# A change to a kernel

A Trainium2 kernel in Tile. Each change is traced through the code before it is run; then its result is given, and at the end why.

## The inputs

From the reference program:

~~~python
D_MODEL = 2048
BATCH = 1
SEQ = 256
DEPTH = 2
CHUNK = 64
Q_BLOCK = 128
N_MIXERS = 2
CONV_WIDTH = 31
N_HEADS = 16
QK_NOPE_DIM = 128
QK_ROPE_DIM = 64
V_HEAD_DIM = 128
Q_LORA_RANK = 512
KV_LORA_RANK = 512
D_FF = 4 * D_MODEL
ROPE_THETA = 10000.0
NORM_EPS = 1e-6
LN_EPS = 1e-5
N_CONV_LAYERS = (DEPTH + 1) // 2
N_MLA_LAYERS = DEPTH // 2
kernel_name = "hybrid_conformer_conv_mla_sqrelu_trunk"
_drawn_inputs = setup_inputs
def setup_inputs(seed: int = 0) -> dict:
    key = jax.random.key(seed)
    ks = iter(jax.random.split(key, 32))
    f32 = jnp.float32
    def dense(shape, fan_in):
        return jax.random.normal(next(ks), shape, f32) * (fan_in ** -0.5)
    def gain(shape):
        return 1.0 + 0.02 * jax.random.normal(next(ks), shape, f32)
    def bias(shape):
        return 0.02 * jax.random.normal(next(ks), shape, f32)
    Nc, Nm, D = N_CONV_LAYERS, N_MLA_LAYERS, D_MODEL
    x = jax.random.normal(next(ks), (BATCH, SEQ, D), f32)
    positions = jnp.broadcast_to(jnp.arange(SEQ, dtype=jnp.int32)[None, :], (BATCH, SEQ))
    return {
        "x": x,
        "positions": positions,
        "norm_mixer_g": gain((DEPTH, D)),
        "norm_mlp_g": gain((DEPTH, D)),
        "conv_w_pw1": dense((Nc, D, 2 * D), D),
        "conv_b_pw1": bias((Nc, 2 * D)),
        "conv_w_dw": dense((Nc, CONV_WIDTH, D), CONV_WIDTH),
        "conv_b_dw": bias((Nc, D)),
        "conv_ln_g": gain((Nc, D)),
        "conv_ln_b": bias((Nc, D)),
        "conv_w_pw2": dense((Nc, D, D), D),
        "conv_b_pw2": bias((Nc, D)),
        "mla_w_in": dense((Nm, D, Q_LORA_RANK + KV_LORA_RANK + QK_ROPE_DIM), D),
        "mla_q_norm_g": gain((Nm, Q_LORA_RANK)),
        "mla_kv_norm_g": gain((Nm, KV_LORA_RANK)),
        "mla_w_q_up": dense((Nm, Q_LORA_RANK, N_HEADS * (QK_NOPE_DIM + QK_ROPE_DIM)), Q_LORA_RANK),
        "mla_w_kv_up": dense((Nm, KV_LORA_RANK, N_HEADS * (QK_NOPE_DIM + V_HEAD_DIM)), KV_LORA_RANK),
        "mla_w_o": dense((Nm, N_HEADS * V_HEAD_DIM, D), N_HEADS * V_HEAD_DIM),
        "mlp_w1": dense((DEPTH, D, D_FF), D),
        "mlp_w2": dense((DEPTH, D_FF, D), D_FF),
        "final_norm_g": gain((D,)),
    }
def setup_inputs(seed=0):
    import zlib
    import numpy as np
    out = dict(_drawn_inputs(seed))
    spreads = {}
    factors = {'norm_mixer_g': 4.019,
     'conv_b_pw1': 4.105,
     'conv_ln_g': 3.94,
     'conv_ln_b': 4.626,
     'conv_b_pw2': 2.671,
     'mla_q_norm_g': 8.0,
     'mla_kv_norm_g': 8.0,
     'final_norm_g': 2.905}
    for name, (base, spread) in spreads.items():
        noise = np.random.default_rng([zlib.crc32(name.encode()), seed]).standard_normal(out[name].shape)
        drawn = base * np.exp(spread * noise) if base else spread * noise
        out[name] = __import__('jax').numpy.asarray(drawn.astype(out[name].dtype))
    for name, factor in factors.items():
        out[name] = (out[name] * factor).astype(out[name].dtype)
    return out
~~~

## The kernel

This version passes the check below. Parts that the changes do not touch are left out, as marked.

~~~python
import math
from contextlib import ExitStack
from fractions import Fraction
import concourse.bass as bass
import concourse.tile as tile
from concourse import mybir
from concourse._compat import with_exitstack
from concourse.masks import make_identity
F32 = mybir.dt.float32
F32R = mybir.dt.float32r
BF16 = mybir.dt.bfloat16
I32 = mybir.dt.int32
AF = mybir.ActivationFunctionType
ALU = mybir.AluOpType
AX = mybir.AxisListType
P = 128
D = 2048
KC = D // P
T = 2
S = T * P
FF = 4 * D
NB = 512
NNB = D // NB
W = 31
PAD = W - 1
H = 16
DN = 128
DR = 64
DV = 128
QR = 512
KR = 512
CHUNK = 64
PARTS = 4
PAD_CONST = 24
PAD_VECS = 16
PAD_SMALL = 8
PAD_RIGHT = 40
PAD_XT = 16
PAD_ASIDE = 16
PAD_KV = 48
PAD_STATS = 48
# ... lines 42 to 55 stand in the diff
LAST_ORDER = ((range(8), range(8)),) * 2
N_S, N_U, N_T = 9, 3, 3
REST_TURN = 3
N_WARM = 14
N_WARM_LN = (4, 20, 6)
TOKENS_AT = 3
EPS = 1e-6
LN_EPS = 1e-5
SCALE = (DN + DR) ** -0.5
NEG = -1.0e30
TWO_PI = 2.0 * math.pi
def two_pi_parts(n, bits=6):
    rest = Fraction("6.283185307179586476925286766559005768394338798750")
    parts, lsb = [], Fraction(1, 8)
    for _ in range(n):
        q = (rest // lsb) * lsb
        parts.append(float(q))
        rest -= q
        lsb /= 1 << bits
    return parts
PI_PARTS = two_pi_parts(9)
@with_exitstack
def trunk_kernel(
    ctx: ExitStack,
    tc: tile.TileContext,
    x: bass.AP,
    positions: bass.AP,
    norm_mixer_g: bass.AP,
    norm_mlp_g: bass.AP,
    conv_w_pw1: bass.AP,
    conv_b_pw1: bass.AP,
    conv_w_dw: bass.AP,
    conv_b_dw: bass.AP,
    conv_ln_g: bass.AP,
    conv_ln_b: bass.AP,
    conv_w_pw2: bass.AP,
    conv_b_pw2: bass.AP,
    mla_w_in: bass.AP,
    mla_q_norm_g: bass.AP,
    mla_kv_norm_g: bass.AP,
    mla_w_q_up: bass.AP,
    mla_w_kv_up: bass.AP,
    mla_w_o: bass.AP,
    mlp_w1: bass.AP,
    mlp_w2: bass.AP,
    final_norm_g: bass.AP,
    inv_freq: bass.AP,
    out: bass.AP,
):
    nc = tc.nc
    PSUM = bass.MemoryType.PSUM
    const = ctx.enter_context(tc.tile_pool(name="const", bufs=1))
    main = ctx.enter_context(tc.tile_pool(name="main", bufs=1))
    wpool = ctx.enter_context(tc.tile_pool(name="wpool", bufs=2))
    small = ctx.enter_context(tc.tile_pool(name="small", bufs=1))
    psum, psum_cx = {}, [ExitStack()]
    def repool(name, **banks):
        psum_cx[0].close()
        psum_cx[0] = ExitStack()
        psum.clear()
        for kind, n in banks.items():
            psum[kind] = psum_cx[0].enter_context(tc.tile_pool(name=kind + name, bufs=n, space=PSUM, reuse_waits="tile"))
    ctx.callback(lambda: psum_cx[0].close())
    const.tile([P, PAD_CONST], F32, name="pad_const")
    small.tile([P, PAD_SMALL], F32, tag="pad_small", name="pad_small", bufs=1)
    edge = ctx.enter_context(tc.tile_pool(name="edge", bufs=1, side="right"))
    pad_right = edge.tile([P, PAD_RIGHT], F32, name="pad_right")
    nc.gpsimd.memset(pad_right, 0.0)
    uid = [0]
    def nm(s):
        uid[0] += 1
        return f"{s}_{uid[0]}"
    def acc_tile():
        return psum["acc"].tile([P, NB], F32, tag="acc", name=nm("acc"))
    def tr_tile():
        return psum["tr"].tile([P, NB], F32, tag="tr", name=nm("tr")) if "tr" in psum else acc_tile()
    def load(srcs, nj, pool=None):
        shape = [P, nj, sum(src.shape[-1] for src in srcs)]
        if pool is None:
            raw = wpool.tile(shape, F32, tag="raw", name=nm("raw"), bufs=3)
# ... lines 136 to 142 left out
    def split_half(raw, h, eng):
        _, nj, cols = raw.shape
        js = slice(h * nj // 2, (h + 1) * nj // 2)
        hi = wpool.tile([P, nj // 2, cols], F32R, tag="hi", name=nm("hi"), bufs=WB)
        lo = wpool.tile([P, nj // 2, cols], F32R, tag="lo", name=nm("lo"), bufs=WB)
        nc.scalar.activation(hi, raw[:, js, :], AF.Copy)
# ... lines 149 to 167 left out
    def hi_part(ps, hi, scale=1.0):
        nc.scalar.activation(hi, ps, AF.Copy, scale=scale)
    def lo_part(ps, hi, lo, scale=None):
        if scale is None:
            nc.vector.tensor_tensor(lo, ps, hi.bitcast(F32), op=ALU.subtract)
        else:
            nc.vector.scalar_tensor_tensor(
                out=lo, in0=ps, scalar=scale, in1=hi.bitcast(F32), op0=ALU.mult, op1=ALU.subtract
# ... lines 176 to 255 left out
    def open_xt(name, pad=0):
        pool = right_pool(name, 1)
        xt[:] = [
            pool.tile([P, KC // NNB, 2 * S], F32R, name=nm("xt")) for _ in range(NNB)
# ... lines 260 to 268 left out
    def residual_stage(last, gain, r_scale=None):
        ssq = small.tile([P, T, NNB], F32, tag="ssq", name=nm("ssq"), bufs=2) if last else None
        def add(n, ps, t):
            sl = slice(n * NB, (n + 1) * NB)
# ... lines 273 to 279 left out
        def prepare(n, only=None):
            sl = slice(n * NB, (n + 1) * NB)
            if last:
# ... lines 283 to 285 left out
                for t in range(T) if only is None else [only]:
                    nc.scalar.activation(spare[-1](), xs[:, t, sl], AF.Square, accum_out=ssq[:, t, n : n + 1])
        return ssq, add, prepare
    def product_A(w, k_lo, nk, hi, lo, add, prepare, blocks=range(NNB), due=(), finish=None, before=None):
        due = list(due)
        for n in blocks:
# ... lines 292 to 298 left out
            for u in range(nk // 4):
                wjs.append(load_split([rows(w, k_lo + 4 * u, 4, n * NB, NB)], 4))
# ... lines 301 to 316 left out
            else:
                for t in range(T):
                    add(n, ps, t)
                due.append(n)
# ... lines 321 to 328 left out
        def __init__(self, prep, run, after=(), now=None):
# ... lines 330 to 334 left out
    def split_into(parts, src):
        nc.scalar.activation(parts[0], src, AF.Copy)
# ... lines 337 to 376 left out
    def mlp(layer, ssq, next_gain, finish=None, before=None, last_w1=None):
# ... lines 378 to 386 left out
        def up_units(hs, q, p, extra):
            held = {}
            def up_unit(b):
# ... lines 390 to 392 left out
                def chunk(h):
# ... lines 394 to 396 left out
                    def run(parts):
                        if not ps:
                            ps.append(acc_tile()[:, :S])
# ... lines 400 to 410 left out
                    def out():
# ... lines 412 to 414 left out
                        if n == 0:
                            nc.scalar.activation(aside, xh(0).bitcast(F32), AF.Copy)
# ... lines 417 to 424 left out
            def square():
                n_s[0] += 1
                v = held["u"]
                if early_s:
                    held["f"] = f = f_tile()
                    open_f.append(f)
                    nc.scalar.activation(f[:, 0:4, :].rearrange("p (b t) n -> p b (t n)", b=2), v, AF.Square)
                    held["src"], shape = f[:, 1:8, :], [P, 7, P]
                else:
                    nc.scalar.activation(v, v, AF.Square)
                    held["src"], shape = v, [P, 2, S]
                held["hl"] = [mp.tile(shape, F32R, tag="s" + c, name=nm("s" + c), bufs=N_S) for c in "hl"]
            def forms():
                if early_s:
                    f = held["f"]
                    nc.vector.tensor_tensor(
                        f[:, 4:6, :], f[:, 0:1, :].broadcast_to([P, 2, P]), f[:, 1:3, :], op=ALU.subtract
# ... lines 442 to 453 left out
        def down_units(hs, q, n2, held, final):
# ... lines 455 to 460 left out
            if last and not made_stage:
                made_stage.append(residual_stage(True, next_gain, r2))
# ... lines 463 to 467 left out
            tail = last and n2 == NNB // 2 - 1 and finish is not None
            kept, kept_uv = [], []
            def xs_add(n, src, t):
                sl = slice(n * NB, (n + 1) * NB)
# ... lines 472 to 525 left out
            def plain_unit(p):
                def chunk(k):
# ... lines 528 to 530 left out
                    def run(parts):
                        if tail and p >= NPAIR - 3:
                            if k == 0:
                                kept.append((p, parts))
# ... lines 535 to 540 left out
                    if p == NPAIR - 2 and last and n2 == NNB // 2 - 1:
# ... lines 542 to 546 left out
            def seven_unit(p, src):
# ... lines 548 to 557 left out
                def close_one():
                    while open_f:
                        todo.pop(0)()
                    kept_uv.append(mp.tile([P, 2, NB], F32, tag="W", name=nm("W"), bufs=1))
                    nc.scalar.activation(kept_uv[0][:, 0, :], banks["P1"], AF.Copy)
# ... lines 563 to 574 left out
                def place():
                    tt.append(mp.tile([P, 2, NB], F32, tag="T", name=nm("T"), bufs=N_T))
                    nc.gpsimd.dma_start(tt[0], src[:, 0:1, :].broadcast_to([P, 2, NB]))
                def join():
                    nc.gpsimd.dma_start(tt[0], src[:, 1:3, :], accum_op=ALU.add)
                places.append(place)
                joins.append(join)
                def one(raw, parts):
                    if closing:
                        sums_left.append(n2)
                    parts["one"] = hi_lo(1)
                    tt.append(mp.tile([P, 2, NB], F32, tag="V", name=nm("V"), bufs=1))
# ... lines 587 to 614 left out
            for p in order:
# ... lines 616 to 623 left out
                made.append(unit)
            return made
        with ExitStack() as cx:
            mp = cx.enter_context(tc.tile_pool(name=f"mp{layer}", bufs=1, reuse_waits="tile"))
# ... lines 628 to 631 left out
            spare.append(lambda: mp.tile([P, 2, NB], F32, tag="W", name=nm("W"), bufs=1)[:, 0, :])
            def norm():
                r = rms_rstd(ssq, NNB, D, "n")
# ... lines 635 to 665 left out
    with ExitStack() as cx:
        cv = cx.enter_context(tc.tile_pool(name="cv", bufs=1, reuse_waits="tile"))
        cv2 = cx.enter_context(tc.tile_pool(name="cv2", bufs=2, reuse_waits="tile"))
        squares_to = cv.tile([P, NB], F32, name="squares_to")
        spare.append(lambda: squares_to)
# ... lines 671 to 683 left out
        cn = cv.tile([P, T, D], F32, tag="tok", name="cn")
# ... lines 685 to 687 left out
        stats = cv.tile([P, T, KC // 2, 6], F32, name="stats")
# ... lines 689 to 697 left out
            elif n < NU + KC // 2:
                raws[n] = load([rows(conv_w_pw2[0], 2 * (n - NU), 2, 0, 2 * NB)], 2)
        def conv_half(n, h):
            if n < NU + KC // 2:
                wjs[n, h] = split_half(raws[n], h, nc.gpsimd if 0 < n + h and (n, h) < (NU + 1, 1) else nc.vector)
        def conv_split(n):
            conv_half(n, 0)
            conv_half(n, 1)
        def conv_w(n, j):
            half = raws[n].shape[1] // 2
            hi, lo = wjs[n, j // half]
            return hi[:, j % half, :], lo[:, j % half, :]
        def conv_mm(c, k0, nk=4):
            for k in range(k0, k0 + nk):
                wh, wl = conv_w(UC * c + k // 8, k % 8)
                for b in range(2):
                    bs = slice(b * P, (b + 1) * P)
                    o = pss[c][b][:, :S]
                    nc.tensor.matmul(o, wh[:, bs], xh(k), start=k == 0, stop=False)
                    nc.tensor.matmul(o, wh[:, bs], xl(k), start=False, stop=False)
                    nc.tensor.matmul(o, wl[:, bs], xh(k), start=False, stop=k == KC - 1)
        pss, ubs, pcs, cas, cts, sides, left = {}, {}, {}, {}, {}, {}, {}
        rest = lambda c: LAST_REST[c - KC + 3] if c > KC - 4 else REST[min(c, 2)]
        n_side = lambda c: LAST_SIDE[c - KC + 3] if c > KC - 4 else SIDE
        tap = lambda c, w: w_dw[:, w * KC + c : w * KC + c + 1]
        def sum_tile():
            return psum["sum"].tile([P, NB], F32, tag="sum", name=nm("sum"))
        def ca_part(c):
            if c // 2 not in cas:
                cas[c // 2] = cv2.tile([P, 2 * S], F32, tag="ca", name=nm("ca"))
            return cas[c // 2][:, c % 2 * S : (c % 2 + 1) * S]
        def glu(c):
            ub = ubs[c] = cv2.tile([P, PAD + S], F32, tag="ub", name=nm("ub"), bufs=3)
            (nc.vector if c == KC - 1 else nc.gpsimd).memset(ub[:, 0:PAD], 0.0)
            sg = cv2.tile([P, S], F32, tag="sg", name=nm("sg"), bufs=1)
            va, ga = pss.pop(c)
            nc.scalar.activation(sg, ga[:, :S], AF.Sigmoid, bias=b_pw1[:, KC + c : KC + c + 1])
            if c == KC - 1:
                nc.vector.scalar_tensor_tensor(
                    out=ub[:, PAD:], in0=va[:, :S], scalar=b_pw1[:, c : c + 1], in1=sg, op0=ALU.add, op1=ALU.mult
                )
            else:
                vb = cv2.tile([P, S], F32, tag="vb", name=nm("vb"), bufs=1)
                nc.scalar.activation(vb, va[:, :S], AF.Identity, bias=b_pw1[:, c : c + 1])
                nc.gpsimd.tensor_tensor(ub[:, PAD:], vb, sg, op=ALU.mult)
        def product(c, w):
            pr = cv2.tile([P, S], F32, tag="tp", name=nm("tp"), bufs=sum(LAST_SIDE))
            nc.scalar.activation(pr, ubs[c][:, w : w + S], AF.Copy, scale=tap(c, w))
            return pr
        def diag(c, w):
            if c == KC - 2:
                t, j = divmod(w - W + BUT_ONE_PE, 4)
                dg = cn[:, t, (KC - 4 + j) * P : (KC - 3 + j) * P]
            else:
                dg = cv2.tile([P, P], F32, tag="dg", name=nm("dg"), bufs=LAST_PE)
            nc.scalar.activation(dg, ident, AF.Copy, scale=tap(c, w))
            return dg
        dgs, last_sum, turns = [], [], {}
        but_one, but_one_sum = [], []
        def last_products(w0, w1):
            for w in range(w0, w1):
                nc.tensor.matmul(
                    last_sum[0], dgs[w], ubs[KC - 1][:, w : w + S], start=w == 0, stop=w == LAST_PE - 1
                )
        def but_one_products():
            but_one_sum.append(acc_tile()[:, :S])
            for i, dg in enumerate(but_one):
                w = W - BUT_ONE_PE + i
                nc.tensor.matmul(
                    but_one_sum[0], dg, ubs[KC - 2][:, w : w + S], start=i == 0, stop=i == BUT_ONE_PE - 1
                )
        def start_sum(c):
            w = 0
            if c < KC - 1:
                pcs[c] = sum_tile()[:, :S]
                nc.scalar.activation(
                    pcs[c], ubs[c][:, 0:S], AF.Identity, bias=b_dw[:, c : c + 1], scale=tap(c, 0)
                )
                w = 1
            else:
                pcs[c] = acc_tile()[:, :S]
                o = sum_tile()[:, :S]
                last_sum.append(o)
                last_products(0, LAST_PE // 2)
                w = LAST_PE
            n = n_side(c)
            sides[c] = [product(c, w + i) for i in range(n)]
            left[c] = list(range(w + n, W - BUT_ONE_PE if c == KC - 2 else W))
            left[c].insert(min(JOIN, len(left[c]) - 1), None)
        def side_sum(c):
            ps = sides[c]
            step = 1
            while step < len(ps):
                for i in range(0, len(ps) - step, 2 * step):
                    nc.gpsimd.tensor_tensor(ps[i], ps[i], ps[i + step], op=ALU.add)
                step *= 2
        def dve_tap(c):
            w = left[c].pop(0)
            out = pcs[c]
            if w is None:
                nc.vector.tensor_tensor(out, out, sides[c][0], op=ALU.add)
                return
            if c == KC - 1 and w == LAST_PE + n_side(c):
                nc.vector.tensor_scalar(
                    out, ubs[c][:, w : w + S], scalar1=tap(c, w), scalar2=b_dw[:, c : c + 1],
                    op0=ALU.mult, op1=ALU.add,
                )
                return
            if not left[c]:
                if c >= KC - 2:
                    half = cv2.tile([P, S], F32, tag="half", name=nm("half"), bufs=1)
                    nc.vector.scalar_tensor_tensor(
                        out=half, in0=ubs[c][:, w : w + S], scalar=tap(c, w), in1=out, op0=ALU.mult, op1=ALU.add
                    )
                    nc.vector.tensor_tensor(ca_part(c), (last_sum if c == KC - 1 else but_one_sum)[0], half, op=ALU.add)
                    return
                out = ca_part(c)
            nc.vector.scalar_tensor_tensor(
                out=out, in0=ubs[c][:, w : w + S], scalar=tap(c, w), in1=pcs[c], op0=ALU.mult, op1=ALU.add
            )
        def dve_taps(c, fill):
            n, last = 0, turns.get("last")
            lead = 0 if c in (0, KC - 1) else LEAD
            while sum(len(v) for v in left.values()) > rest(c):
                ready = [k for k in sorted(left) if left[k] and (k < c or n >= lead)]
                if not ready:
                    break
                if ready[-1] == KC - 1 and len(left[KC - 1]) == 1 and len(ready) > 1:
                    ready.pop()
                k = next((k for k in ready[:2] if k != last), None)
                if fill and (k is None or n >= FILL_AT[c == KC - 1]):
                    fill.pop(0)()
                if k is None:
                    k = ready[0]
                if c == KC - 1 and k == c and len(left[c]) == 1:
                    while fill:
                        fill.pop(0)()
                dve_tap(k)
                if c == KC - 1 and k == KC - 3 and not left[k]:
                    to_tokens(k)
                    last_products(LAST_PE // 2, LAST_PE - TOKENS_AT)
                if c == KC - 1 and k == KC - 2 and not left[k]:
                    to_tokens(k)
                    last_products(LAST_PE - TOKENS_AT, LAST_PE)
                last = turns["last"] = k
                n += 1
            while fill:
                fill.pop(0)()
        def to_tokens(c):
            if c % 2 == 0:
                cts[c // 2] = acc_tile() if c == KC - 2 else tr_tile()
            ct = cts[c // 2]
            for t in range(T):
                q = 2 * t + c % 2
                nc.tensor.transpose(
# ... lines 853 to 869 stand in the diff
        for i in range(4):
            w_rows.append(cv.tile([P, P], F32, tag="stage", name=nm("stage"), bufs=6))
            taps = conv_w_dw[0].rearrange("w (c p) -> (w c) p", p=P)[i * NW : (i + 1) * NW, :]
            nc.sync.dma_start(w_rows[i][:NW, :], taps)
        conv_load(2)
        vecs2_rows = stage_rows(cv, vec_rows2, nc.sync)
# ... lines 876 to 881 stand in the diff
            ms0 = cv.tile([P, T], F32, name="ms0")
            for h in range(2):
                hs = slice(h * D // 2, (h + 1) * D // 2)
                nc.scalar.activation(xn[:, 1, hs], xs[:, 1, hs], AF.Square, accum_out=xsq[:, h : h + 1])
            for n in range(NNB):
                nc.vector.bn_stats(xst[:, n, :], xs[:, 0, n * NB : (n + 1) * NB])
            turn((vecs, vecs_cv), vecs_rows)
            keep_warm(xs[:, 1, D - P :], N_WARM)
            nc.vector.bn_aggr(xmv, xst.rearrange("p a b -> p (a b)"))
            nc.vector.tensor_tensor(ms0[:, 0:1], xmv[:, 0:1], xmv[:, 0:1], op=ALU.mult)
            nc.vector.tensor_tensor(ms0[:, 0:1], ms0[:, 0:1], xmv[:, 1:2], op=ALU.add)
            nc.vector.tensor_scalar(
                ms0[:, 1:2], xsq[:, 0:1], scalar1=xsq[:, 1:2], scalar2=1.0 / D, op0=ALU.add, op1=ALU.mult
            )
            r0 = rsqrt(ms0, T, EPS, "n")
            def norm0(n):
                for t in range(T):
                    nc.vector.tensor_scalar(
                        xn[:, t, n * NB : (n + 1) * NB], xs[:, t, n * NB : (n + 1) * NB],
                        scalar1=r0[:, t : t + 1], scalar2=None, op0=ALU.mult,
                    )
            def turn0(n):
                for j in range(2):
                    pt = acc_tile() if n == 2 else sum_tile() if n == 1 or j == 1 else None
                    to_T(xn, 4 * n + 2 * j, xh, xl, g_mix[0], pt)
            for n in range(NNB):
                norm0(n)
            conv_half(0, 0)
            turn0(0)
            conv_half(0, 1)
            conv_load(3)
            turn0(1)
            pss[0] = [acc_tile() for _ in range(2)]
            conv_half(1, 0)
            turn0(2)
            conv_half(1, 1)
            conv_mm(0, 0)
            turn0(3)
            conv_mm(0, 4)
            conv_load(4)
            turn((vecs2_cv, vecs2), vecs2_rows)
            conv_mm(0, 8)
            pt = tr_tile()
            for i in range(4):
                nc.tensor.transpose(pt[:, i * NW : (i + 1) * NW], w_rows[i][:NW, :], ident[:NW, :NW])
            nc.vector.tensor_copy(w_dw, pt[:, : 4 * NW])
            conv_split(2)
            conv_mm(0, 12)
            for c in range(1, KC + 1):
                n = UC * c
                conv_load(n + 3)
# ... lines 933 to 940 stand in the diff
                    conv_half(n + 1, 0)
                start_sum(c - 1)
                if c < KC:
                    conv_half(n + 1, 1)
                    dve_taps(c - 1, fill)
                    conv_load(n + 4)
                    side_sum(c - 1)
                    conv_mm(c, 0, 8)
                    if c < KC - 1:
                        conv_half(n + 2, 0)
                        conv_half(n + 2, 1)
                else:
                    side_sum(c - 1)
                    conv_half(n, 0)
                    conv_half(n, 1)
                    conv_half(n + 1, 0)
                    warm(AF.Sqrt)
                    dve_taps(c - 1, fill)
                    conv_load(n + 4)
                for f in copies:
                    f()
                if c < KC:
                    conv_mm(c, 8)
                    if c > KC - 4:
                        dgs.extend(diag(KC - 1, w) for w in range(len(dgs), min(len(dgs) + 8, LAST_PE)))
                    if c == KC - 1:
                        but_one.extend(diag(KC - 2, w) for w in range(W - BUT_ONE_PE, W))
                    if c > 2:
                        to_tokens(c - 3)
# ... lines 970 to 977 stand in the diff
                nc.vector.bn_aggr(mv[:, t, :], stats[:, t, :, :].rearrange("p a b -> p (a b)"))
            rl = rsqrt(mv[:, :, 1], T, LN_EPS, "n")
            warm(AF.Silu)
            repool("m", acc=8)
            ps2 = [[acc_tile() for _ in range(T)] for _ in range(2)]
            def ln_norm(jj):
                ks = slice(2 * jj * P, (2 * jj + 2) * P)
                for t in range(T):
                    nc.vector.tensor_scalar(
                        cn[:, t, ks], cn[:, t, ks], scalar1=mv[:, t, 0:1], scalar2=rl[:, t : t + 1],
                        op0=ALU.subtract, op1=ALU.mult,
                    )
            def ln_swish(jj):
                pt = tr_tile()
                for j in range(2):
                    k = 2 * jj + j
                    for t in range(T):
                        nc.tensor.transpose(
                            pt[:, j * S + t * P : j * S + (t + 1) * P], cn[:, t, k * P : (k + 1) * P], ident
                        )
                sp = pt.rearrange("p (j n) -> p j n", j=2)
                for ks in ((0, 1), (1, 2)) if jj == 0 else ((0, 2),):
                    for j in range(*ks):
                        k = 2 * jj + j
                        nc.scalar.activation(
                            sp[:, j, :], sp[:, j, :], AF.Silu, bias=ln_b[:, k : k + 1], scale=ln_g[:, k : k + 1]
                        )
                    js, ks = slice(*ks), slice(2 * jj + ks[0], 2 * jj + ks[1])
                    nc.scalar.activation(sh[:, ks, :], sp[:, js, :], AF.Copy)
                    nc.vector.tensor_tensor(sl_[:, ks, :], sp[:, js, :], sh[:, ks, :].bitcast(F32), op=ALU.subtract)
            sh_kt = lambda k, t: sh[:, k, t * P : (t + 1) * P]
            sl_kt = lambda k, t: sl_[:, k, t * P : (t + 1) * P]
            NP = KC // 2
            for jj in range(3):
                ln_norm(jj)
            for jj in range(2):
                ln_swish(jj)
            keep_warm(ident, N_WARM_LN[2])
            for m in range(NP):
                if m + 3 < NP:
                    ln_norm(m + 3)
                if 0 < m < NP - 2:
                    ln_swish(m + 2)
                for j in range(2):
                    if m == 0 and j == 1:
                        ln_swish(2)
                    k = 2 * m + j
                    wh, wl = conv_w(NU + m, j)
                    for b in range(2):
                        bs = slice(b * NB, (b + 1) * NB)
                        for t in range(T):
                            mm3(ps2[b][t], sh_kt(k, t), sl_kt(k, t), wh[:, bs], wl[:, bs], k == 0, k == KC - 1)
                    if m == 0 and j == 0:
                        conv_half(NU + 1, 1)
                conv_split(NU + m + 2)
                conv_load(NU + m + 5)
                t, i = divmod(m, NNB)
                sl = slice(i * NB, (i + 1) * NB)
                nc.vector.tensor_tensor(xs[:, t, sl], xs[:, t, sl], b2[:, sl], op=ALU.add)
        open_xt("xt0", PAD_XT)
        ssq, add, prepare = residual_stage(True, g_mlp[0])
        for b in range(2):
            for t in range(T):
                add(b, ps2[b], t)
        product_A(conv_w_pw2[0], 0, KC, sh_kt, sl_kt, add, prepare, range(2, NNB), range(2))
    HR = DR // 2
    with tc.tile_pool(name="rt", bufs=1, reuse_waits="tile") as rt:
        pos_i = rt.tile([P, T], I32, name="pos_i")
        nc.scalar.dma_start(pos_i, positions[0].rearrange("(t p) -> p t", p=P))
        pos = rt.tile([P, T], F32, name="pos")
        nc.vector.tensor_copy(pos, pos_i)
        fr = rt.tile([P, HR], F32, name="fr")
        nc.scalar.dma_start(fr, inv_freq[0:1, :].partition_broadcast(P))
        an = rt.tile([P, T, HR], F32, name="an")
        for t in range(T):
            nc.vector.tensor_scalar(an[:, t, :], fr, scalar1=pos[:, t : t + 1], scalar2=None, op0=ALU.mult)
        MAGIC = 1.5 * 2.0**23
        BIG = 2048.0
        k1 = rt.tile([P, T, HR], F32, name="k1")
        k2 = rt.tile([P, T, HR], F32, name="k2")
# ... lines 1058 to 1094 left out
    with ExitStack() as cx:
# ... lines 1096 to 1098 left out
        spare.append(lambda: scratch)
        def rope(dst, src, t, nh, eng):
            a, b = src[:, :, 0:HR], src[:, :, HR:DR]
            cb = cos[:, t : t + 1, :].broadcast_to([P, nh, HR])
            sb = sin[:, t : t + 1, :].broadcast_to([P, nh, HR])
# ... lines 1104 to 1117 left out
        def unit(key, srcs, shape):
            pieces[key] = len(units)
            units.append((srcs, shape))
# ... lines 1121 to 1127 left out
        def q_units(g):
            hs = slice(g * HG, (g + 1) * HG)
# ... lines 1130 to 1162 left out
        def start_unit(key, h):
            n = pieces[key]
            pending.append((n + LOOK, h))
# ... lines 1166 to 1184 left out
        for t in range(T):
            row = slice(DR + t * (P - DR) // 2, DR + t * (P - DR) // 2 + 1)
            nc.vector.memset(mk[row, (t + 1) * P - CHUNK : (t + 1) * P], NEG)
            nc.vector.memset(mq[row, t * P : t * P + CHUNK], 1.0)
        nc.scalar.activation(kpB[DR:, :], mk[DR:, :], AF.Copy)
        for i in range(2):
            for j in range(HG):
                nc.scalar.activation(qpB[i][DR:, j, :], mq[DR:, :], AF.Copy)
# ... lines 1193 to 1197 left out
        def squares(src, dim):
            sq = small.tile([P, T, 1], F32, tag="sq", name=nm("sq"))
            for t in range(T):
                nc.scalar.activation(scratch, src[:, t, :dim], AF.Square, accum_out=sq[:, t, :])
# ... lines 1202 to 1215 left out
        def kv_piece(g, i, c):
# ... lines 1217 to 1223 left out
            if c < 2:
                o = po[:, :S]
                ns = slice(c * (DN + DV), c * (DN + DV) + DN)
# ... lines 1227 to 1232 left out
            else:
                t = c - 2
                ts = slice(t * P, (t + 1) * P)
# ... lines 1236 to 1240 left out
        def qn_piece(g, i):
# ... lines 1242 to 1247 left out
            ns = slice(i * DN, (i + 1) * DN)
# ... lines 1249 to 1254 left out
        def qp_piece(g, t):
# ... lines 1256 to 1258 left out
            ts = slice(t * P, (t + 1) * P)
# ... lines 1260 to 1263 left out
            nc.scalar.activation(qr, o.rearrange("p (h n) -> p h n", h=HG), AF.Copy)
# ... lines 1265 to 1267 left out
            later.append([4 if g == 0 else 3, lambda: qp_parts(qp, hl)])
# ... lines 1269 to 1280 left out
        def qp_turn(g, m):
# ... lines 1282 to 1291 left out
            hs = slice(2 * m, 2 * m + 2)
            o = pt.rearrange("p (i n) -> p i n", i=2)
            nc.scalar.activation(qpAs[g][:, hs, :], o, AF.Copy)
            nc.scalar.activation(qpB[g % 2][:DR, hs, :], o[:DR], AF.Copy)
# ... lines 1296 to 1306 left out
        def scores(h):
# ... lines 1308 to 1312 left out
            for t, at_, n in sides:
                o = ss[:, at_ : at_ + n]
                ts = slice(t * P, (t + 1) * P)
# ... lines 1316 to 1322 left out
            for t, at_, n in sides:
                nc.scalar.activation(
                    pr[:, at_ : at_ + n], ss[:, at_ : at_ + n], AF.Exp, bias=mx[:, t : t + 1], scale=SCALE,
                    accum_out=zs[:, t : t + 1],
# ... lines 1327 to 1333 left out
        def weights_turn(h):
# ... lines 1335 to 1339 left out
            nc.scalar.activation(pT, pt[:, : 3 * P], AF.Copy)
        def values(h):
            g, i = divmod(h, HG)
            pT = pTs.pop(h)
            vs = slice(i * DV, (i + 1) * DV)
# ... lines 1345 to 1352 left out
        def o_piece(k):
# ... lines 1354 to 1358 left out
            for b in range(2):
                bs = slice(b * NB, (b + 1) * NB)
                for t in range(T):
                    mm3(ps_o[b][t], oh_kt(k, t), ol_kt(k, t), wh[:, bs], wl[:, bs], k == 0, k == H - 1)
        with tc.manual_schedule():
# ... lines 1364 to 1371 left out
            for k in range(KC):
# ... lines 1373 to 1377 left out
                if k == KC - 4:
                    r = rms_rstd(ssq, NNB, D, "n")
                wh, wl = w_at(("kv", u), j)
                for t in range(T):
                    for i in range(2):
                        ns = slice(i * NKV, (i + 1) * NKV)
                        mm3(ps[t][i][:, :NKV], xh_kt(k, t), xl_kt(k, t), wh[:, ns], wl[:, ns], k == 0, k == KC - 1)
            for t in range(T):
                for i in range(2):
                    nc.scalar.activation(
                        ckv[:, t, i * NKV : (i + 1) * NKV], ps[t][i][:, :NKV], AF.Copy, scale=r[:, t : t + 1]
                    )
            ps = [acc_tile() for _ in range(T)]
            for k in range(KC):
# ... lines 1392 to 1400 left out
                if k == 3:
                    normed(ckv, KR, sq)
                    kps = []
                    for t in range(T):
# ... lines 1405 to 1410 left out
                        kps.append(hhl.rearrange("p a b -> p (a b)").bitcast(F32))
# ... lines 1412 to 1415 left out
                if k == 13:
# ... lines 1417 to 1420 left out
                    nc.scalar.activation(kpA, pt[:, :S], AF.Copy)
                    nc.scalar.activation(kpB[:DR, :], pt[:DR, S:], AF.Copy)
            cq = at.tile([P, T, QR], F32, tag="cx", name="cq")
            for t in range(T):
                nc.scalar.activation(cq[:, t, :], ps[t], AF.Copy, scale=r[:, t : t + 1])
            sq = squares(cq, QR)
            gp.append(right_pool("gp", 2))
# ... lines 1428 to 1488 left out
        product_A(mla_w_o[0], 0, H, oh_kt, ol_kt, add, prepare, range(2, NNB), range(2))
# ... lines 1490 to 1494 left out
    def gained(t, n):
        sl = slice(n * NB, (n + 1) * NB)
        nc.vector.tensor_tensor(xs[:, t, sl], xs[:, t, sl], fin["g"][:, sl], op=ALU.mult)
    def finish(ssq, t):
# ... lines 1499 to 1502 left out
        n = NNB - 1
# ... lines 1504 to 1506 left out
        n = NNB - 2
# ... lines 1508 to 1513 left out
        for n in range(NNB):
            ob = xs[:, t, n * NB : (n + 1) * NB]
            if n >= NNB // 2:
# ... lines 1517 to 1519 left out
            else:
                nc.scalar.activation(ob, ob, AF.Copy, scale=y)
            nc.sync.dma_start(out[0, t * P : (t + 1) * P, n * NB : (n + 1) * NB], ob)
    part = []
    def before(ssq):
        for t in range(T):
            m = small.tile([P, 1], F32, tag="msp", name=nm("msp"), bufs=2)
            nc.vector.tensor_reduce(m, ssq[:, t, : NNB // 2], axis=AX.X, op=ALU.add)
            nc.vector.tensor_scalar(m, m, scalar1=1.0 / D, scalar2=EPS, op0=ALU.mult, op1=ALU.add)
            part.append(m)
            for n in range(NNB // 2):
# ... lines 1531 to 1537 left out
def kernel(**inputs):
# ... lines 1539 to 1546 left out
    w2 = w2.reshape(2, FF // P // 2, 2, P, NNB // 2, 2, NB).transpose(0, 1, 4, 3, 2, 5, 6)
    given["mlp_w1"] = np.ascontiguousarray(w1).reshape(2, FF // P, P, D)
    given["mlp_w2"] = np.ascontiguousarray(w2).reshape(2, FF // P // 2, NNB // 2, P, 4 * NB)
    given["inv_freq"] = (10000.0 ** (-np.arange(0, DR, 2, dtype=np.float64) / DR)).astype(np.float32)[None, :]
    for name, a in given.items():
        arrays[f"in_{name}"] = a
        args.append(nc.dram_tensor(f"in_{name}", a.shape, mybir.dt.from_np(a.dtype), kind="ExternalInput").ap())
    args.append(nc.dram_tensor("out_0", (1, S, D), F32, kind="ExternalOutput").ap())
# ... lines 1555 to 1558 left out
~~~

## The check

Each version is built for the chip and then run in the instruction-level simulator with its race detector on. The run must end, and the outputs must be finite and agree with the reference within bounds. A version can fail by a data race, a semaphore race, a deadlock, NaN or inf, wrong values, a read of memory that it has not written, or a refusal by the build. The simulator fills memory that was never written with NaN and refuses most reads of bytes that still belong to an earlier tile. Tile gives a tile its slot at its first write; tiles of one tag take their slots in the order in which the code first writes them, while other ready work may be reordered; a deadlock over slots is found when the kernel is built.

## Change 1, to the kernel above

~~~diff
--- before.py
+++ after.py
@@ -42,14 +42,14 @@
 PAD_O = 16
 WB = 6
 LOOK = WB // 2 - 1
-LAST_PE = 18
-BUT_ONE_PE = 8
+LAST_PE = 16
+BUT_ONE_PE = 4
 SIDE = 2
 LAST_SIDE = (3, 6, 6)
 JOIN = 14
 LEAD = 7
 REST = (16, 18, 22)
-LAST_REST = (20, 16, 0)
+LAST_REST = (16, 8, 0)
 FILL_AT = (5, 15)
 AHEAD = 10
 LAST_SEVENS = ((range(4), range(4)), (range(3), range(3)))
@@ -853,17 +853,31 @@
                     ct[:, q * P : (q + 1) * P], ca_part(c)[:, t * P : (t + 1) * P], ident
                 )
         def ln_stats(c):
-            fill = []
-            if c % 2 == 1:
-                ct = cts[c // 2]
+            if c % 2 == 0:
+                return [], []
+            m, ct = c // 2, cts[c // 2]
+            ks = slice((c - 1) * P, (c + 1) * P)
+            def copy():
+                nc.scalar.activation(cn[:, :, ks], ct.rearrange("p (t n) -> p t n", t=T), AF.Copy)
+            def sums():
+                s = xst[:, m % NNB, :T]
                 for t in range(T):
-                    fill.append(
-                        lambda t=t: nc.vector.bn_stats(stats[:, t, c // 2, :], ct[:, t * S : (t + 1) * S])
+                    nc.scalar.activation(
+                        cn[:, t, ks], ct[:, t * S : (t + 1) * S], AF.Copy, accum_out=s[:, t : t + 1]
                     )
-                fill.append(lambda: nc.scalar.activation(
-                    cn[:, :, (c - 1) * P : (c + 1) * P], ct.rearrange("p (t n) -> p t n", t=T), AF.Copy
-                ))
-            return fill
+                nc.scalar.activation(
+                    stats[:, :, m, 1:5:3], s.unsqueeze(2).broadcast_to([P, T, 2]), AF.Copy, scale=1.0 / S
+                )
+                for t in range(T):
+                    nc.scalar.activation(
+                        squares_to[:, t * S : (t + 1) * S], cn[:, t, ks], AF.Square, bias=stats[:, t, m, 1:2],
+                        scale=-1.0, accum_out=stats[:, t, m, 2:3],
+                    )
+            if c < KC - 1:
+                return [], [sums]
+            return [
+                lambda t=t: nc.vector.bn_stats(stats[:, t, m, :], ct[:, t * S : (t + 1) * S]) for t in range(T)
+            ], [copy]
         conv_load(0)
         conv_load(1)
         w_rows = []
@@ -876,6 +890,8 @@
         nc.sync.dma_start(b2, conv_b_pw2[0:1, :].partition_broadcast(P))
         with tc.manual_schedule():
             warm(AF.Sqrt)
+            nc.gpsimd.memset(stats[:, :, : KC // 2 - 1, 0:4:3], S / 2.0)
+            nc.gpsimd.memset(stats[:, :, : KC // 2 - 1, 5:6], 0.0)
             xst = cv.tile([P, NNB, 6], F32, name="xst")
             xsq = cv.tile([P, 2], F32, name="xsq")
             xmv = cv.tile([P, 2], F32, name="xmv")
@@ -933,8 +949,7 @@
                 if c == KC:
                     but_one_products()
                 glu(c - 1)
-                fill = ln_stats(c - 4 if c < KC else KC - 3) if c > 3 else []
-                fill, copies = fill[:T], fill[T:]
+                fill, copies = ln_stats(c - 4 if c < KC else KC - 3) if c > 3 else ([], [])
                 if c < KC:
                     pss[c] = [acc_tile() for _ in range(2)]
                 if c < KC:
@@ -970,8 +985,9 @@
                     conv_mm(c, 12)
             keep_warm(ident, N_WARM_LN[0])
             to_tokens(KC - 1)
-            for f in ln_stats(KC - 1):
-                f()
+            for fs in ln_stats(KC - 1):
+                for f in fs:
+                    f()
             keep_warm(ident, N_WARM_LN[1])
             mv = small.tile([P, T, 2], F32, tag="mv", name=nm("mv"))
             for t in range(T):
~~~

### Trace

1. The diff, in order.
 - Constants: `LAST_PE` 18 to 16, `BUT_ONE_PE` 8 to 4, `LAST_REST` (20, 16, 0) to (16, 8, 0). They touch the `dg` slots, the `cn` area lent to `diag`, the tap lists `left`, and how many taps each `dve_taps` leaves over.
 - `ln_stats`: returns a pair (fill, copies). Chunks m = 0..6 get sums on ScalarE through `xst`, `stats` and `squares_to`; m = 7 keeps `bn_stats` and a copy.
 - Two GpSimd memsets of fields 0, 3 and 5 of `stats` for m < 7.
 - Main loop: the pair is unpacked directly. Tail: both lists are run.

2. `BUT_ONE_PE` = 4. `divmod(w - W + 4, 4)` for w = 27..30 gives t = 0, j = 0..3, so the diagonals are `cn[:, 0, 12*P:16*P]`. `but_one_products` reads them at the start of iteration 16, before the copies list and the tail write those columns. In that product `start=i == 0` and `stop=i == 3` frame the group. It closes.

3. `LAST_PE` = 16. `dgs.extend` runs at c = 13, 14, 15 with 8, 8 and 0 new diagonals: 16 in total, for `bufs=LAST_PE`. The three product calls would cover 0..8, 8..13 and 13..16. The sums are complete only if all three calls are issued; the last two hang on events inside `dve_taps`.

4. Tap list lengths. For c up to 12: w = 3..30 plus None, 29. For c = 13: side 3, w = 4..30 plus None, 28. For c = 14: side 6, `range(7, 27)` plus None, 21 (17 before). For c = 15: `range(22, 31)` plus None, 10, with None at `min(14, 8)` = 8, and tap 22 taking the `tensor_scalar` branch since `LAST_PE + n_side(c)` = 22. The list itself is sound.

5. Question: do taps of 13 still end in the call with c = 15? The trigger reads `if c == KC - 1 and k == KC - 3 and not left[k]:` followed by `to_tokens(k)`. The loop has to be run by hand.
 - dve_taps(0): 29 down to rest 16, last = 0.
 - dve_taps(1): 45 to 18. Seven lead taps leave 9 of list 0; list 0 then empties, leaving 18 of list 1, last = 1.
 - dve_taps(2): 47 to 22. Lead leaves 11 of list 1; 18 alternating turns leave 2 and 20, last = 1.
 - dve_taps(3): 51 to 22. The first seven turns take 2 from list 1 and 5 from list 2; 22 more leave list 2 at 4, list 3 at 18, last = 2.
 - dve_taps(4): leaves list 3 at 3, list 4 at 19, last = 3.
 - dve_taps(5): leaves 4 and 18, last = 4, the state after 3 shifted by two. So the pattern has period two, and after dve_taps(12) it is list 11 at 3, list 12 at 19, last = 11.

6. dve_taps(13), new rest 16: 3 + 19 + 28 = 50, so 34 turns. The first seven are 12, 11, 12, 11, 12, 11, 12: list 11 is empty, list 12 at 15. The next 27 start with 13: list 13 gives 14 and list 12 gives 13. Left: list 12 at 2, list 13 at 14, last = 13.

7. dve_taps(14), new rest 8: 2 + 14 + 21 = 37, so 29 turns. `lead` is 7.
 - Turns 0..6: 12, 13, 12, 13, 13, 13, 13. List 12 is empty, list 13 at 9, last = 13.
 - Turns 7..24 alternate 14 and 13, nine each: list 13 is at 0, list 14 at 12.
 - Turns 25..28 take 14 alone: list 14 at 8, total 8, the loop ends.
 List 13 becomes empty here, with c = 14, where `c == KC - 1` is false. No `to_tokens` and no `last_products` follow.

8. Cross-check on the old constants. dve_taps(13) with rest 20 ran 30 turns and left list 12 at 4, list 13 at 16. dve_taps(14), with 17 for list 14 and rest 16, ran 21 turns: seven leads emptied list 12 and left 13 at 13; 14 more left list 13 at 6 and list 14 at 10. List 13 then ended inside dve_taps(15), so the trigger fired. The count agrees with a passing kernel.

9. dve_taps(15) after the change: lists 14 at 8 and 15 at 10. `ready` holds only keys with a non-empty list, so k = 13 never occurs. Other callers of `to_tokens`: the main loop's `to_tokens(c - 3)` under c < KC reaches at most 12; the k = `KC - 2` trigger does 14; the tail does 15. Chunk 13 is transposed by nobody. `last_products(LAST_PE // 2, LAST_PE - TOKENS_AT)`, diagonals 8..12, is never issued either.

10. What is read then. At iteration 16 `ln_stats(KC - 3)` returns `[], [sums]` with `ct = cts[6]`, a tile made by `to_tokens(12)`. That call writes q = 2*t + 0, columns 0:128 and 256:384. The columns of q = 1 and 3, 128:256 and 384:512, were for `to_tokens(13)`. `sums` reads `ct[:, t * S : (t + 1) * S]`, columns 0:256 and 256:512, unconditionally, once `dve_taps` has ended. Half of those columns was never written for this tile. The earlier tiles of the transpose pool filled whole banks, so these bytes are an earlier tile's or unwritten. Either way the read is refused. The pool's bank count is in left-out lines, but it does not alter this.

11. Remaining places. The memsets give counts of 128 in fields 0 and 3 and zero in 5; `1:5:3` is fields 1 and 4, the two means. Field 2 holds the squared deviations over all 256 columns. If the record is count, mean, count times variance for two halves, as the passing `bn_aggr` use suggests, the totals match; the Trainium skill does not state the record layout. Scale -1 with bias mean gives (mean - x) squared.

12. The new ScalarE reads of PSUM are allowed by the PSUM page's engine table, and the GpSimd memsets touch only SBUF `stats`. `xst` is bound before the first `sums` call, at iteration 5, and its `norm0` statistics have been consumed by then. `squares_to` is 512 wide, and two 256 halves fit. `ub` with three slots: list 12 is empty before `glu(15)`, so no slot cycle arises there. `tp` with 15 slots: the products of 15 reuse those of 10, 11 and 12, all consumed.

13. Weighing. The missing transpose of chunk 13 is certain on every schedule, since the tap order is fixed in Python. The first effect met is `sums` reading unwritten quarters of `cts[6]`. The five taps missing from channel block 15 would give wrong values, but only behind that. The forecast is a read of memory not written for its tile.

Verdict before the run: it reads memory that it has not written, or goes out of bounds (chance of passing: 3 in 100).

### Result

The version read memory that it had not written, or went out of bounds.

~~~text
RuntimeError: Attempt to read data for psum tensor tr_347_2926 (id: 66) accessed memory that's potentially conflicting with
  - tr_300_2560 (line 131, id: 59)
~~~

## Trying a fix

Steps 7, 9 and 10 found this fault. The message's psum tensor tr_347 is the tile `cts[6]`, half filled by `to_tokens(12)`; tr_300 is the earlier tile whose bytes remain. The repair must supply `to_tokens(13)` and diagonals 8 to 12 although list 13 is already empty.

~~~diff
--- before.py
+++ after.py
@@ -819,4 +819,7 @@
             n, last = 0, turns.get("last")
             lead = 0 if c in (0, KC - 1) else LEAD
+            if c == KC - 1 and not left[KC - 3]:
+                to_tokens(KC - 3)
+                last_products(LAST_PE // 2, LAST_PE - TOKENS_AT)
             while sum(len(v) for v in left.values()) > rest(c):
                 ready = [k for k in sorted(left) if left[k] and (k < c or n >= lead)]
~~~

At the start of `dve_taps(15)` the block of chunk 13 is finished, and `start_sum(15)` has issued diagonals 0 to 7. The added calls fill the rest of `cts[6]` and issue 8 to 12. List 14 still holds 8 entries, so its trigger issues 13 to 15 before the last tap of 15. No tile is added. The remaining risk is that the hand-built `stats` records, hidden until now, give wrong values; their form looks sound. Chance of passing: 87 in 100.

The patched version passed the check.

The passing run confirms that chunk 13's transposes and diagonals 8 to 12 were what was missing, and that the `stats` records hold within the check's bounds. No run tested the two added calls apart, and the patched version was not run on a chip. The patch cures the fault and gives up no part of the change. With these constants the old `k == KC - 3` trigger can no longer fire. The calls could also stand in the main loop at `c == KC`, after `start_sum(c - 1)`. That tr_347 is `cts[6]`, stated as fact in the try, is likely, since the message gives only a tile name.

## Why change 1 failed

The rule that decides is the refusal of bytes that still belong to an earlier tile; it comes from the check. Before the change, list 13 still held 6 taps after `dve_taps(14)`, so it ran out inside the call whose condition tests for that event.

On a chip (not run) block 13 would take stale PSUM values, since the Trainium skill's PSUM page says that nothing resets data within a process, and block 15 would lose five taps.

The trace in hindsight. Steps 5 to 7 decided it, and they hold on a recount. Step 8 also recounts. Step 10 left open whether the bytes were "an earlier tile's or unwritten"; the message settles on an earlier tile. Step 10's statement that the earlier tiles of the transpose pool filled whole banks is too wide. The tile copied to `w_dw` is written only in its first `4 * NW` columns, which are 496 of 512 if the four loads just cover the 31 * 16 tap rows. Neither point changes the forecast. Step 11 rested on an assumed `bn_stats` record layout. The patched version keeps those lines, so within the check's bounds the simulator accepts them. The second fault, which step 13 placed behind the first, never showed in a message of its own; the patched version issues diagonals 8 to 12 beside the missing transposes.

To carry over. When a change alters how many taps each call leaves over, replay the turns and check that every action tied to a list becoming empty still meets that moment in the call its condition names. Then check that the tile it should fill is fully written before it is read.
